# A change to a kernel

A Trainium2 kernel in Tile for eight cores. Each change is traced through the code before it is run; then its result is given, and at the end why.

## The inputs

From the reference program:

~~~python
D_MODEL = 1024
BATCH = 1
SEQ = 256
DEPTH = 2
EPS = 1e-6
D_FF = 4 * D_MODEL
CONV_CH = D_MODEL // 2
CONV_WIDTH = 31
ATTN_HEAD_DIM = 64
ATTN_HEADS = (D_MODEL // 2) // ATTN_HEAD_DIM
ATTN_WIDTH = ATTN_HEADS * ATTN_HEAD_DIM
MOBA_BLOCK = 256
MOBA_TOP_K = 3
MOBA_Q_CHUNK = 32
AB_IN_WIDTH = 2 * CONV_CH + 3 * ATTN_WIDTH
AB_OUT_WIDTH = CONV_CH + ATTN_WIDTH
LRU_WIDTH = D_MODEL
LRU_HEADS = 8
LRU_BLOCK = LRU_WIDTH // LRU_HEADS
LRU_CONV_WIDTH = 4
LRU_C = 8.0
N_EVEN = (DEPTH + 1) // 2
N_ODD = DEPTH // 2
kernel_name = "hybrid_conformer_moba_rglru_block"
_drawn_inputs = setup_float32
def setup_float32(seed: int = 0) -> dict:
    key = jax.random.key(0)
    ks = iter(jax.random.split(key, 32))
    f32 = jnp.float32
    def nrm(shape, fan_in):
        return jax.random.normal(next(ks), shape, f32) * (fan_in ** -0.5)
    def gain(shape):
        return 1.0 + 0.02 * jax.random.normal(next(ks), shape, f32)
    def bias(shape):
        return 0.01 * jax.random.normal(next(ks), shape, f32)
    x = jax.random.normal(next(ks), (BATCH, SEQ, D_MODEL), f32)
    a_c = jax.random.uniform(next(ks), (N_ODD, LRU_WIDTH), f32, 0.9, 0.999)
    a_base = a_c ** (1.0 / LRU_C)
    lam = jnp.log(a_base) - jnp.log1p(-a_base)
    return {
        "x": x,
        "mix_norm": gain((DEPTH, D_MODEL)),
        "mlp_norm": gain((DEPTH, D_MODEL)),
        "w_up": nrm((DEPTH, D_MODEL, D_FF), D_MODEL),
        "w_down": nrm((DEPTH, D_FF, D_MODEL), D_FF),
        "ab_w_in": nrm((N_EVEN, D_MODEL, AB_IN_WIDTH), D_MODEL),
        "ab_conv_w": nrm((N_EVEN, CONV_WIDTH, CONV_CH), CONV_WIDTH),
        "ab_ln_g": gain((N_EVEN, CONV_CH)),
        "ab_ln_b": bias((N_EVEN, CONV_CH)),
        "ab_w_out": nrm((N_EVEN, AB_OUT_WIDTH, D_MODEL), AB_OUT_WIDTH),
        "c_w_in": nrm((N_ODD, D_MODEL, 2 * LRU_WIDTH), D_MODEL),
        "c_conv_w": nrm((N_ODD, LRU_CONV_WIDTH, LRU_WIDTH), LRU_CONV_WIDTH),
        "c_conv_b": bias((N_ODD, LRU_WIDTH)),
        "c_w_r": nrm((N_ODD, LRU_HEADS, LRU_BLOCK, LRU_BLOCK), LRU_BLOCK),
        "c_b_r": bias((N_ODD, LRU_HEADS, LRU_BLOCK)),
        "c_w_i": nrm((N_ODD, LRU_HEADS, LRU_BLOCK, LRU_BLOCK), LRU_BLOCK),
        "c_b_i": bias((N_ODD, LRU_HEADS, LRU_BLOCK)),
        "c_lambda": lam,
        "c_w_out": nrm((N_ODD, LRU_WIDTH, D_MODEL), LRU_WIDTH),
        "final_norm": gain((D_MODEL,)),
    }
def setup_float32(seed=0):
    import zlib
    import numpy as np
    out = dict(_drawn_inputs(seed))
    spreads = {}
    factors = {'mix_norm': 2.85,
     'ab_ln_g': 14.1,
     'ab_ln_b': 27.884,
     'c_conv_b': 23.405,
     'c_b_r': 64.0,
     'c_b_i': 81.824,
     'final_norm': 23.476,
     'mlp_norm': 5.207}
    for name, (base, spread) in spreads.items():
        noise = np.random.default_rng([zlib.crc32(name.encode()), seed]).standard_normal(out[name].shape)
        drawn = base * np.exp(spread * noise) if base else spread * noise
        out[name] = __import__('jax').numpy.asarray(drawn.astype(out[name].dtype))
    for name, factor in factors.items():
        out[name] = (out[name] * factor).astype(out[name].dtype)
    return out
def setup_inputs():
    return {k: jnp.asarray(v).astype(jnp.bfloat16) for k, v in setup_float32(0).items()}
~~~

## The kernel

This version passes the check below. Lines that stand in the diff are not repeated here, as marked.

~~~python
from concourse import mybir
import concourse.bass as bass
from concourse.masks import make_identity
AF = mybir.ActivationFunctionType
OP = mybir.AluOpType
AX = mybir.AxisListType
BF = mybir.dt.bfloat16
F32 = mybir.dt.float32
MESH = ("core_a", "core_b", "hbm")
GROUPS = [list(range(8))]
EPS = 1e-6
LOG_SET = "natural_log_exp_and_others"
def input_shard_spec():
    return {
        "w_up": (None, None, MESH),
        "w_down": (None, MESH, None),
        "ab_conv_w": (None, None, MESH),
        "ab_w_out": (None, None, "hbm"),
        "c_w_out": (None, None, "hbm"),
        "c_conv_w": (None, None, MESH),
        "c_conv_b": (None, MESH),
        "c_w_r": (None, MESH, None, None),
        "c_b_r": (None, MESH, None),
        "c_w_i": (None, MESH, None, None),
        "c_b_i": (None, MESH, None),
        "c_lambda": (None, MESH),
    }
def kernel(tc, ins, outs):
    with tc.sbuf_pool(name="sb", bufs=1) as sb, tc.psum_pool(name="ps", bufs=1) as psp:
        with tc.manual_schedule():
            body(tc, ins, outs, sb, psp)
def body(tc, ins, outs, sb, psp):
    nc = tc.nc
    V, S, P, T = nc.vector, nc.scalar, nc.gpsimd, nc.tensor
    out = outs[0]
    def st(shape, dt, name):
        return sb.tile(shape, dt, name=name)
    def bank(shape, dt, b, name):
        return psp.tile(shape, dt, name=name, tag="bank%d" % b)
    xs = st([128, 2, 1024], BF, "xs")
    nc.sync.dma_start(out=xs[:, 0, :], in_=ins["x"][0, 0:128, :])
    nc.scalar.dma_start(out=xs[:, 1, :], in_=ins["x"][0, 128:256, :])
# ... lines 43 to 50 stand in the diff
    half = pid % 2
    pidv = nc.vector.partition_id()
    halfv = pidv % 2
    win = st([128, 8, 5, 64], BF, "win")
# ... lines 55 to 61 stand in the diff
    xo = st([64, 512], BF, "xo")
    nc.sync.dma_start(out=xo[:], in_=ins["x"][0, bass.ds((pid // 2) * 64, 64), bass.ds(half * 512, 512)])
    wo0 = st([128, 8, 512], BF, "wo0")
    for h in (1, 0):
        for q in range(2):
            nc.sync.dma_start(
                out=wo0[:, 4 * h + 2 * q : 4 * h + 2 * q + 2, :],
                in_=ins["ab_w_out"][0, 512 * h : 512 * h + 512, :].rearrange("(p b) c -> p b c", b=4)[:, 2 * q : 2 * q + 2, :],
            )
    prC = st([8, 128], BF, "prC")
    nc.sync.dma_start(out=prC[0:4, :], in_=ins["c_conv_w"][0])
    for r, nm in ((4, "c_conv_b"), (7, "c_lambda")):
        nc.sync.dma_start(out=prC[r : r + 1, :], in_=ins[nm][:, :])
    for r, nm in ((5, "c_b_r"), (6, "c_b_i")):
        nc.sync.dma_start(out=prC[r : r + 1, :], in_=ins[nm][:, 0, :])
    wup = [st([128, 8, 512], BF, "wup%d" % i) for i in range(2)]
    wdn = [st([128, 4, 1024], BF, "wdn%d" % i) for i in range(2)]
    cwi = st([128, 8, 2, 128], BF, "cwi")
    wri = st([128, 2, 128], BF, "wri")
    wo1 = st([128, 8, 512], BF, "wo1")
    gf = st([128, 256], BF, "gf")
    gate_n = [0]
    def gate(t):
        P.memset(t, 0.0)
    def load_up(i, k0):
        nc.sync.dma_start(out=wup[i][:, k0 : k0 + 2, :], in_=ins["w_up"][i, 128 * k0 : 128 * k0 + 256, :].rearrange("(k p) c -> p k c", p=128))
    def load_dn(i, f):
        nc.sync.dma_start(out=wdn[i][:, f, :], in_=ins["w_down"][i, 128 * f : 128 * f + 128, :])
    def load_cwi():
        csrc = ins["c_w_in"][0].rearrange("(k p) (g c) -> p k g c", p=128, g=2)
        for g in (1, 0):
            for q in range(2):
                nc.sync.dma_start(out=cwi[:, 4 * q : 4 * q + 4, g, :], in_=csrc[:, 4 * q : 4 * q + 4, g, bass.ds(pid * 128, 128)])
        nc.sync.dma_start(out=wri[:, 0, :], in_=ins["c_w_r"][0, 0])
        nc.sync.dma_start(out=wri[:, 1, :], in_=ins["c_w_i"][0, 0])
    def load_wo1():
        for q in range(4):
            nc.sync.dma_start(out=wo1[:, 2 * q : 2 * q + 2, :], in_=ins["c_w_out"][0, 256 * q : 256 * q + 256, :].rearrange("(r p) c -> p r c", p=128))
    def load_gf():
        for q in range(4):
            nc.sync.dma_start(
                out=gf[32 * q : 32 * q + 32, :],
                in_=ins["final_norm"][256 * q : 256 * q + 256].partition_broadcast(32),
            )
    zc = st([64, 4, 2, 64], BF, "zc")
    ya = st([64, 4, 2, 64], BF, "ya")
# ... lines 108 to 114 stand in the diff
    cx = st([128, 4, 8, 2, 32], BF, "cx")
    r2 = st([128, 32], F32, "r2")
    rb2 = st([128, 8, 32], F32, "rb2")
# ... lines 118 to 124 stand in the diff
        cx_sems = cc.sems[len(shared) - 1 :]
        def send(dst, src, pat, kind="rearrange", **kw):
            send_to(dst[:], sem_of[id(dst)], src, pat, kind, **kw)
        def send_to(dst, s, src, pat, kind="rearrange", **kw):
            inc = cc.remote_dma_broadcast_einops(dst, src, remote_sem=s, **{kind: pat}, **kw)
            cc.wait_inc(s, inc, acquire=[dst])
        idb = st([128, 128], BF, "idb")
        make_identity(nc, idb[:])
        onesb = st([128, 128], BF, "onesb")
        V.memset(onesb[:], 1.0)
        wrm = st([128, 512], BF, "wrm")
        V.memset(wrm[:], 0.0)
        nwarm = [0]
        def warm(n, cols=256):
            nwarm[0] += 1
            pwm = bank([128, 512], F32, 7, "pwm%d" % nwarm[0])
            for _ in range(n):
                T.matmul(pwm[:, 0:cols], onesb[:], wrm[:, 0:cols], start=True, stop=True)
        epst = st([128, 1], F32, "epst")
        V.memset(epst[:], EPS)
        nhalf = st([128, 2], F32, "nhalf")
        V.memset(nhalf[:], -0.5)
        quart = st([128, 1], F32, "quart")
        V.memset(quart[:], 0.25)
        stab = st([128, 8], F32, "stab")
        for h in range(8):
            V.memset(stab[:, h : h + 1], 2.0 ** -(h + 1))
        slope = st([128, 1], F32, "slope")
        V.tensor_copy(slope[:], stab[:, bass.ds(pidv, 1)])
        idf = st([128, 128], F32, "idf")
        V.tensor_copy(idf[:], idb[:])
        id2 = st([128, 64], F32, "id2")
        V.tensor_scalar(id2[0:64, :], idf[0:64, 0:64], 0.5, None, op0=OP.mult)
        V.tensor_scalar(id2[64:128, :], idf[64:128, 64:128], 0.5, None, op0=OP.mult)
        dist = st([128, 384], F32, "dist")
        P.iota(dist[:, 0:128], [[1, 128]], base=0, channel_multiplier=-1, allow_small_or_imprecise_dtypes=True)
        P.iota(dist[:, 128:384], [[1, 256]], base=-128, channel_multiplier=-1, allow_small_or_imprecise_dtypes=True)
        bias0 = st([128, 384], BF, "bias0")
        V.tensor_scalar(bias0[:], dist[:], slope[:], None, op0=OP.mult)
        bias = st([128, 384], BF, "bias")
        P.affine_select(bias[:, 0:128], bias0[:, 0:128], [[-1, 128]], OP.is_ge, -1e30, base=0, channel_multiplier=1)
        P.affine_select(bias[:, 128:384], bias0[:, 128:384], [[-1, 256]], OP.is_ge, -1e30, base=128, channel_multiplier=1)
        onesf = st([128, 128], F32, "onesf")
        P.memset(onesf[:], 1.0)
        onel = st([128, 128], BF, "onel")
        P.memset(onel[:], 1.0 / 512)
        z2 = st([128, 288], BF, "z2")
# ... lines 172 to 226 stand in the diff
            T.matmul(pvg[:], win[:, k, 0:2, :], xt[:, k, :], start=(n == 0), stop=(n == 7))
        prb = bank([128, 256], F32, 6, "prb")
        for i in range(2):
            T.matmul(prb[:, 128 * i : 128 * i + 128], onesf[:], dg[:, i, :], start=True, stop=True)
        rbx = st([128, 256], F32, "rbx")
        S.copy(rbx[:], prb[:])
        pqk = bank([128, 256], F32, 4, "pqk")
        for k in range(8):
            T.matmul(pqk[:], win[:, k, 2:4, :], xt[:, k, :], start=(k == 0), stop=(k == 7))
        psc = bank([128, 384], F32, 5, "psc")
        gt = st([64, 256], F32, "gt")
        V.tensor_tensor(gt[:], pvg[64:128, :], rbx[64:128, :], op=OP.mult)
        S.activation(gt[:], gt[:], AF.Tanh, scale=0.5)
        vt = st([64, 256], F32, "vt")
        V.tensor_tensor(vt[:], pvg[0:64, :], rbx[0:64, :], op=OP.mult)
        qT = st([64, 256], BF, "qT")
        kT = st([64, 256], BF, "kT")
        for h in range(2):
            hs_ = slice(128 * h, 128 * h + 128)
            V.scalar_tensor_tensor(z2[0:64, 30 + 128 * h : 158 + 128 * h], gt[:, hs_], 1.0, vt[:, hs_], op0=OP.add, op1=OP.mult)
            V.scalar_tensor_tensor(z2[64:128, 29 + 128 * h : 157 + 128 * h], gt[:, hs_], 1.0, vt[:, hs_], op0=OP.add, op1=OP.mult)
        V.scalar_tensor_tensor(qT[:], pqk[0:64, :], 0.125, rbx[0:64, :], op0=OP.mult, op1=OP.mult)
        V.tensor_tensor(kT[:], pqk[64:128, :], rbx[64:128, :], op=OP.mult)
        T.matmul(psc[:, 0:128], idb[:], bias[:, 0:128], start=True, stop=False, skip_group_check=True)
        T.matmul(psc[:, 128:384], idb[:], bias[:, 128:384], start=False, stop=False, skip_group_check=True)
        pv = bank([128, 2, 64], F32, 2, "pv")
        for i in range(2):
            for k in range(8):
                T.matmul(pv[:, i, :], xt[:, k, 128 * i : 128 * i + 128], win[:, k, 4, :], start=(k == 0), stop=(k == 7))
        vb = st([128, 2, 64], BF, "vb")
# ... lines 257 to 262 stand in the diff
            a = src[:].rearrange("p (s t) -> p s t", s=2).unsqueeze(2).broadcast_to([64, 2, 2, 64])
            if eng is S:
                S.copy(d, a)
            else:
                V.tensor_copy(d, a)
        for h in range(2):
            for j in range(16):
                T.matmul(pcv[h][:], dd[:, j, :], z2[:, 128 * h + 2 * j : 128 * h + 2 * j + 128], start=(j == 0), stop=(j == 15))
            dup_half(zc, pcv[h], h, (V, S)[h])
        T.matmul(psc[:, 128:384], qT[:, 128:256], kT[:], start=False, stop=True, skip_group_check=True)
# ... lines 273 to 279 stand in the diff
        rs = st([128, 2], F32, "rs")
        pe = st([128, 384], BF, "pe")
        sl = (slice(0, 128), slice(128, 384))
        for i in (1, 0):
            V.tensor_reduce(nmx[:, i : i + 1], psc[:, sl[i]], axis=AX.X, op=OP.max, negate=True)
            S.activation(pe[:, sl[i]], psc[:, sl[i]], AF.Exp, bias=nmx[:, i : i + 1], accum_out=sm[:, i : i + 1])
        warm(6)
        zsq = st([128, 4, 64], BF, "zsq")
        V.tensor_tensor(zsq[:], zcr[:], zcr[:], op=OP.mult)
        pst = bank([128, 2, 64], F32, 2, "pst")
        pst2 = bank([128, 64], F32, 6, "pst2")
        for b in range(4):
            T.matmul(pst[:, 0, :], onel[:], zcr[:, b, :], start=(b == 0), stop=(b == 3))
        for b in range(4):
# ... lines 294 to 300 stand in the diff
        rstd = st([128, 64], F32, "rstd")
        def bc_b(ap):
            return ap.unsqueeze(1).broadcast_to([128, 4, 64])
        def probs(i):
            V.tensor_scalar(pe[:, sl[i]], pe[:, sl[i]], rs[:, i : i + 1], None, op0=OP.mult)
# ... lines 306 to 311 stand in the diff
        V.tensor_tensor(var[:], pst2[:], var[:], op=OP.subtract)
        V.reciprocal(rs[:, 0:1], sm[:, 0:1])
        V.tensor_scalar(var[:], var[:], 0.0, None, op0=OP.max)
        probs(0)
# ... lines 316 to 386 stand in the diff
            for n in range(4):
                for f in range(4):
                    mm(f, n)
            x1 = own_x1(i)
            sq = st([128, 8, 32], BF, "sq1_%d" % i)
            P.tensor_tensor(sq[:], x1, x1, op=OP.mult)
            for f in range(4):
                for n in range(4, 8):
                    mm(f, n)
                rl = st([128, 256], F32, "rl%d_%d" % (i, f))
                S.activation(rl[:], pz[f][:], AF.Relu)
# ... lines 398 to 406 stand in the diff
                    pd[m] = bank([128, 256], F32, (0, 5, 7, 1, 3, 4, 6, 0)[m], "pd%d_%d" % (i, m))
                T.matmul(pd[m][:], wdn[i][:, f, 128 * m : 128 * m + 128], hid[f][:], start=(f == 0), stop=(f == 3))
            def evac(m):
                src = pd[m][:].rearrange("p (s t) -> p s t", s=8)
                dst = dn[i][m // 2][:, :, m % 2, :]
                if m % 2 == 0:
                    S.copy(dst, src)
                else:
                    V.tensor_copy(dst, src)
                    send(dr[i][m // 2], dn[i][m // 2][:], "R p S m t -> S p R m t")
            for f in range(4):
                for m in range(4):
                    mm(m, f)
# ... lines 420 to 425 stand in the diff
            V.tensor_tensor(xm[:], x1, bc_m(vv[:], 8), op=OP.mult)
            for m in range(4, 8):
                for f in range(4):
                    mm(m, f)
# ... lines 430 to 460 stand in the diff
        hid, x1, sq = up(0)
        lam = prCT[:, 7:8]
# ... lines 463 to 481 stand in the diff
            prCT[:, 0:4].unsqueeze(2).broadcast_to([128, 4, 128]),
            op=OP.mult,
        )
        sq2 = st([128, 8, 32], BF, "sq2")
        pxr = bank([128, 256], F32, 4, "pxr")
        pg = bank([128, 256], F32, 6, "pg")
        pm2 = bank([128, 32], F32, 0, "pm2")
        def cmm(p):
            for g, ps in ((1, pxr), (0, pg)):
                for k in (2 * p, 2 * p + 1):
                    T.matmul(ps[:], cwi[:, k, g, :], cx[:, p, :, k % 2, :], start=(k == 0), stop=(k == 7))
# ... lines 493 to 510 stand in the diff
        S.activation(r2[:], r2[:], AF.Exp, scale=-0.5)
        S.preload_act_table_set("exp_and_others")
        send(rb2, r2[:], "R p t -> S p R t", "repeat")
        gate(wo1[0:1, 0, 0:1])
        load_wo1()
        for k0 in (0, 4, 2, 6):
            load_up(1, k0)
        load_gf()
        cmm(1)
        cmm(2)
# ... lines 521 to 562 stand in the diff
            V.tensor_copy(
                res1[:, 2 * a : 2 * a + 2, :].rearrange("p m (r t) -> p m r t", r=2),
                cx[:, bass.ds(halfv * 2 + a, 1), bass.ds((pidv // 2) * 2, 2), :, :].rearrange("p o r m t -> p (o m) r t"),
            )
        for k in (0, 4, 2, 6):
            scale_up(1, k, V)
        for k in (1, 5, 3, 7):
            scale_up(1, k, S)
        warm(24)
        out_proj(1, wo1, lambda kt: ycr[:, kt, :], (range(8),), res1)
        gate(wdn[1][0:1, 0, 0:1])
        for f in range(4):
            load_dn(1, f)
        warm(8)
        hid, x3, sq3 = up(1)
        rq, xm = down(1, hid, x3, sq3, lambda m: None)
        pft = bank([128, 256], BF, 4, "pft")
        pms = bank([128, 1], F32, 6, "pms")
        sq4 = st([128, 8, 4, 32], BF, "sq4")
        x4 = st([128, 8, 32], BF, "x4")
        def fin_t(p):
            for mi in range(2):
                T.transpose(pft[32 * p : 32 * p + 32, 128 * mi : 128 * mi + 128], x4[:, 2 * p + mi, :], idb[:])
# ... lines 586 to 614 stand in the diff
~~~

## The check

Each version is built for the chip and then run in the instruction-level simulator with its race detector on. The run must end, and the outputs must be finite and agree with the reference within bounds. A version can fail by a data race, a semaphore race, a deadlock, NaN or inf, wrong values, a read of memory that it has not written, or a refusal by the build. The simulator fills memory that was never written with NaN and refuses most reads of bytes that still belong to an earlier tile. Tile gives a tile its slot at its first write; tiles of one tag take their slots in the order in which the code first writes them, while other ready work may be reordered; a deadlock over slots is found when the kernel is built.

## Change 1, to the kernel above

~~~diff
--- before.py
+++ after.py
@@ -43,8 +43,9 @@
     S.preload_act_table_set("exp_and_others")
     prA = st([16, 128], BF, "prA")
     nc.scalar.dma_start(out=prA[:], in_=ins["mix_norm"][:, :].rearrange("a (k p) -> (a k) p", p=128))
-    prB = st([32, 128], BF, "prB")
+    prB = st([16, 128], BF, "prB")
     V.memset(prB[:], 0.0)
+    prM = st([16, 128], BF, "prM")
     nc.scalar.dma_start(out=prB[0:15, :], in_=ins["ab_conv_w"][0, 0:30, :].rearrange("(j two) c -> j (two c)", two=2))
     nc.scalar.dma_start(out=prB[15:16, 0:64], in_=ins["ab_conv_w"][0, 30:31, :])
     pid = nc.sync.partition_id()
@@ -55,7 +56,7 @@
     wsrc = ins["ab_w_in"][0].rearrange("(k p) (g c) -> p k g c", p=128, g=5)
     for g in (1, 0, 2, 3, 4):
         nc.sync.dma_start(out=win[:, :, g, :], in_=wsrc[:, :, g, bass.ds(pid * 64, 64)])
-    nc.sync.dma_start(out=prB[16:32, :], in_=ins["mlp_norm"][:, :].rearrange("a (k p) -> (a k) p", p=128))
+    nc.sync.dma_start(out=prM[:], in_=ins["mlp_norm"][:, :].rearrange("a (k p) -> (a k) p", p=128))
     lnp = st([128, 2, 4], BF, "lnp")
     nc.sync.dma_start(out=lnp[:, 0, :], in_=ins["ab_ln_g"][0].rearrange("(p b) -> p b", b=4))
     nc.sync.dma_start(out=lnp[:, 1, :], in_=ins["ab_ln_b"][0].rearrange("(p b) -> p b", b=4))
@@ -108,7 +109,7 @@
     zcr = st([128, 4, 64], BF, "zcr")
     yar = st([128, 4, 64], BF, "yar")
     xg = [st([128, 4, 64], BF, "xg%d" % i) for i in range(2)]
-    hx = [[st([128, 8, 2, 64], BF, "hx%d_%d" % (i, p)) for p in range(2)] for i in range(2)]
+    hx = [[st([128, 8, 64], BF, "hx%d_%d" % (i, p)) for p in range(4)] for i in range(2)]
     dn = [[st([128, 8, 2, 32], BF, "dn%d_%d" % (i, p)) for p in range(4)] for i in range(2)]
     dr = [[st([128, 8, 2, 32], BF, "dr%d_%d" % (i, p)) for p in range(4)] for i in range(2)]
     x2b = st([128, 8, 32], BF, "x2b")
@@ -118,7 +119,7 @@
     yc = st([128, 4, 2, 64], BF, "yc")
     ycr = st([128, 8, 64], BF, "ycr")
     fo = st([128, 256], BF, "fo")
-    fr = [st([64, 8, 256], BF, "fr%d" % h) for h in range(2)]
+    fr = [st([32, 8, 256], BF, "fr%d" % q) for q in range(4)]
     shared = [zcr, yar, *hx[0], *hx[1], *dr[0], *dr[1], rb2, ycr, *fr, cx]
     with tc.collective(replica_groups=GROUPS, shared_outs=[t[:] for t in shared], sems=len(shared) + 3) as cc:
         sem_of = {id(t): s for t, s in zip(shared, cc.sems)}
@@ -172,55 +173,66 @@
         P.memset(z2[:], 0.0)
         xp = st([128, 260], BF, "xp")
         P.memset(xp[:], 0.0)
-        ssq = st([128, 2], F32, "ssq")
+        ssq = st([128, 3], F32, "ssq")
         junk0 = st([128, 1024], BF, "junk0")
         junk1 = st([128, 1024], BF, "junk1")
+        S.activation(junk0[:], xs[:, 0, :], AF.Square, scale=1.0 / 32, accum_out=ssq[:, 0:1])
+        S.activation(junk0[:, 0:512], xs[:, 1, 0:512], AF.Square, scale=1.0 / 32, accum_out=ssq[:, 1:2])
         V.scalar_tensor_tensor(
-            junk1[:], xs[:, 1, :], 1.0 / 1024, xs[:, 1, :], op0=OP.mult, op1=OP.mult, accum_out=ssq[:, 1:2]
+            junk1[:, 0:512], xs[:, 1, 512:1024], 1.0 / 1024, xs[:, 1, 512:1024], op0=OP.mult, op1=OP.mult, accum_out=ssq[:, 2:3]
         )
-        S.activation(junk0[:], xs[:, 0, :], AF.Square, scale=1.0 / 32, accum_out=ssq[:, 0:1])
+        rx = st([128, 2], F32, "rx")
+        sse = st([128, 2], F32, "sse")
+        P.tensor_tensor(sse[:, 0:1], ssq[:, 0:1], epst[:], op=OP.add)
+        P.tensor_tensor(rx[:, 0:1], sse[:, 0:1], nhalf[:, 0:1], op=OP.pow)
+        V.scalar_tensor_tensor(sse[:, 1:2], ssq[:, 1:2], EPS, ssq[:, 2:3], op0=OP.add, op1=OP.add)
+        P.tensor_tensor(rx[:, 1:2], sse[:, 1:2], nhalf[:, 0:1], op=OP.pow)
         pxb = [bank([128, 3, 256], BF, b, "px%d" % b) for b in (0, 1, 5)]
         def px(k):
             return pxb[k // 3][:, k % 3, :]
         warm(5)
         prAT = st([128, 16], F32, "prAT")
         ppa = bank([128, 16], BF, 2, "ppa")
-        prBT = st([128, 32], F32, "prBT")
-        ppb = bank([128, 32], BF, 6, "ppb")
-        for i in (1, 0):
+        prBT = st([128, 16], F32, "prBT")
+        ppb = bank([128, 16], BF, 4, "ppb")
+        for i in range(2):
             for k in range(8):
                 T.transpose(px(k)[:, 128 * i : 128 * i + 128], xs[:, i, 128 * k : 128 * k + 128], idb[:])
-            if i == 1:
+            if i == 0:
                 T.transpose(ppa[:], prA[:], idb[0:16, 0:16])
-                warm(1)
+        T.transpose(ppb[:], prB[:], idb[0:16, 0:16])
         V.tensor_copy(prAT[:], ppa[:])
+        V.tensor_copy(prBT[:], ppb[:])
+        warm(4)
         def gmix(a, k):
             return prAT[:, 8 * a + k : 8 * a + k + 1]
         xt = st([128, 8, 256], BF, "xt")
+        dg = st([128, 2, 128], F32, "dg")
         dve_k = (0, 1, 2, 6, 7)
         for k in range(8):
             if k in dve_k:
                 V.tensor_scalar(xt[:, k, :], px(k), gmix(0, k), None, op0=OP.mult)
             else:
                 S.activation(xt[:, k, :], px(k), AF.Copy, scale=gmix(0, k))
-            if k == 1:
-                V.tensor_scalar(ssq[:], ssq[:], EPS, None, op0=OP.add)
-                rx = st([128, 2], F32, "rx")
-                P.tensor_tensor(rx[:], ssq[:], nhalf[:], op=OP.pow)
-        T.transpose(ppb[:], prB[:], idb[0:32, 0:32])
-        V.tensor_copy(prBT[:], ppb[:])
-        dg = st([128, 2, 128], F32, "dg")
-        for i in range(2):
-            V.tensor_scalar(dg[:, i, :], idf[:], rx[:, i : i + 1], None, op0=OP.mult)
+            if k in (1, 2):
+                V.tensor_scalar(dg[:, k - 1, :], idf[:], rx[:, k - 1 : k], None, op0=OP.mult)
         dd = st([128, 16, 64], BF, "dd")
         P.tensor_tensor(
             dd[:],
             id2[:].unsqueeze(1).broadcast_to([128, 16, 64]),
-            prBT[:, 0:16].unsqueeze(2).broadcast_to([128, 16, 64]),
+            prBT[:].unsqueeze(2).broadcast_to([128, 16, 64]),
             op=OP.mult,
         )
         def gmlp(a, k):
-            return prBT[:, 16 + 8 * a + k : 16 + 8 * a + k + 1]
+            return prMT[:, 8 * a + k : 8 * a + k + 1]
+        prMT = st([128, 16], F32, "prMT")
+        def scale_w(w, k, g, eng):
+            if eng is S:
+                S.activation(w, w, AF.Copy, scale=g)
+            else:
+                eng.tensor_scalar(w, w, g, None, op0=OP.mult)
+        def scale_up(i, k, eng):
+            scale_w(wup[i][:, k, :], k, gmlp(i, k), eng)
         korder = (0, 3, 1, 4, 2, 5, 6, 7)
         pvg = bank([128, 256], F32, 3, "pvg")
         for n, k in enumerate(korder):
@@ -257,6 +269,16 @@
         for i in range(2):
             S.activation(vb[:, i, :], pv[:, i, :], AF.Copy, scale=rx[:, i : i + 1])
         S.preload_act_table_set(LOG_SET)
+        pxo = bank([128, 4, 64], BF, 1, "pxo")
+        for k in range(4):
+            T.transpose(pxo[:, k, :], xo[:, 128 * k : 128 * k + 128], idb[0:64, 0:64])
+        ppm = bank([128, 16], BF, 3, "ppm")
+        T.transpose(ppm[:], prM[:], idb[0:16, 0:16])
+        xres = st([128, 4, 64], F32, "xres")
+        S.copy(xres[:], pxo[:])
+        S.copy(prMT[:], ppm[:])
+        lnf = st([128, 2, 4], F32, "lnf")
+        S.copy(lnf[:], lnp[:])
         pcv = [bank([64, 128], F32, b, "pcv%d" % b) for b in (6, 0)]
         def dup_half(dst, src, h, eng):
             d = dst[:, 2 * h : 2 * h + 2, :, :]
@@ -273,7 +295,7 @@
         T.matmul(psc[:, 0:128], qT[:, 0:128], kT[:, 0:128], start=False, stop=True, skip_group_check=True)
         send(zcr, zc[:].rearrange("p s d t -> p (s d) t"), "R (a b) S t -> S (R a) b t", sizes={"b": 4})
         gate(wup[0][0:1, 0, 0:1])
-        for k0 in (0, 4):
+        for k0 in (0, 4, 2, 6):
             load_up(0, k0)
         nmx = st([128, 2], F32, "nmx")
         sm = st([128, 2], F32, "sm")
@@ -294,7 +316,6 @@
             T.matmul(pst2[:], onel[:], zsq[:, b, :], start=(b == 0), stop=(b == 3))
         mu = st([128, 64], F32, "mu")
         var = st([128, 64], F32, "var")
-        lnf = st([128, 2, 4], F32, "lnf")
         ppt = bank([128, 3, 128], BF, 1, "ppt")
         pt = st([128, 3, 128], BF, "pt")
         zd = st([128, 4, 64], F32, "zd")
@@ -306,6 +327,8 @@
             for j in ((1, 2), (0,))[1 - i]:
                 T.transpose(ppt[:, j, :], pe[:, 128 * j : 128 * j + 128], idb[:])
         V.tensor_copy(mu[:], pst[:, 0, :])
+        P.tensor_tensor(zd[:], zcr[:], bc_b(mu[:]), op=OP.subtract)
+        P.tensor_tensor(zd[:], zd[:], lnf[:, 0, :].unsqueeze(2).broadcast_to([128, 4, 64]), op=OP.mult)
         V.reciprocal(rs[:, 1:2], sm[:, 1:2])
         V.tensor_tensor(var[:], mu[:], mu[:], op=OP.mult)
         probs(1)
@@ -316,71 +339,54 @@
         S.activation(rstd[:], var[:], AF.Ln, bias=epst[:])
         S.activation(rstd[:], rstd[:], AF.Exp, scale=-0.5)
         S.preload_act_table_set("silu_and_others")
-        V.tensor_copy(lnf[:], lnp[:])
         V.tensor_copy(pt[:], ppt[:])
-        V.tensor_tensor(zd[:], zcr[:], bc_b(mu[:]), op=OP.subtract)
+        warm(4)
         po = [bank([64, 128], F32, b, "po%d" % b) for b in (3, 4)]
         T.matmul(po[1][:], vb[:, 0, :], pt[:, 1, :], start=True, stop=False)
         T.matmul(po[1][:], vb[:, 1, :], pt[:, 2, :], start=False, stop=True)
         T.matmul(po[0][:], vb[:, 0, :], pt[:, 0, :], start=True, stop=True)
-        V.tensor_tensor(zd[:], zd[:], lnf[:, 0, :].unsqueeze(2).broadcast_to([128, 4, 64]), op=OP.mult)
-        dup_half(ya, po[1], 1, V)
-        dup_half(ya, po[0], 0, V)
+        dup_half(ya, po[1], 1, S)
+        dup_half(ya, po[0], 0, S)
         send(yar, ya[:].rearrange("p s d t -> p (s d) t"), "R (a b) S t -> S (R a) b t", sizes={"b": 4})
-        gate(wup[0][0:1, 2, 0:1])
-        for k0 in (2, 6):
-            load_up(0, k0)
-        load_dn(0, 0)
+        gate(wdn[0][0:1, 0, 0:1])
+        for f in (0, 1):
+            load_dn(0, f)
         V.tensor_tensor(zd[:], zd[:], bc_b(rstd[:]), op=OP.mult)
         V.tensor_tensor(zd[:], zd[:], lnf[:, 1, :].unsqueeze(2).broadcast_to([128, 4, 64]), op=OP.add)
         ycv = st([128, 4, 64], BF, "ycv")
         S.activation(ycv[:], zd[:], AF.Silu)
-        pxo = bank([128, 4, 64], BF, 6, "pxo")
-        for k in range(4):
-            T.transpose(pxo[:, k, :], xo[:, 128 * k : 128 * k + 128], idb[0:64, 0:64])
-        xres = st([128, 4, 64], F32, "xres")
-        V.tensor_copy(xres[:], pxo[:])
-        warm(10)
-        def scale_w(w, k, g, eng):
-            if eng is S:
-                S.activation(w, w, AF.Copy, scale=g)
-            else:
-                eng.tensor_scalar(w, w, g, None, op0=OP.mult)
-        def scale_up(i, k, eng):
-            scale_w(wup[i][:, k, :], k, gmlp(i, k), eng)
+        for k in (0, 4):
+            scale_up(0, k, V)
+        warm(6)
         def out_proj(i, w, rhs_of, groups, res, before=None):
-            pw = [bank([128, 2, 64], F32, (0, 5)[p], "pw%d_%d" % (i, p)) for p in range(2)]
+            pw = [bank([128, 64], F32, (0, 5, 2, 4)[m], "pw%d_%d" % (i, m)) for m in range(4)]
             for gi, grp in enumerate(groups):
                 if gi and before:
                     before()
-                for p in range(2):
+                for m in range(4):
                     for n, kt in enumerate(grp):
-                        for mi in range(2):
-                            m = 2 * p + mi
-                            first = gi == 0 and n == 0 and mi == 0
-                            last = gi == len(groups) - 1 and n == len(grp) - 1
-                            T.matmul(
-                                pw[p][:, mi, :], w[:, kt, 128 * m : 128 * m + 128], rhs_of(kt),
-                                start=first, stop=last, skip_group_check=True,
-                            )
+                        T.matmul(
+                            pw[m][:], w[:, kt, 128 * m : 128 * m + 128], rhs_of(kt),
+                            start=(gi == 0 and n == 0), stop=(gi == len(groups) - 1 and n == len(grp) - 1),
+                        )
                     if gi == len(groups) - 1:
-                        V.tensor_tensor(xg[i][:, 2 * p : 2 * p + 2, :], pw[p][:], res[:, 2 * p : 2 * p + 2, :], op=OP.add)
-                        send(hx[i][p], xg[i][:, 2 * p : 2 * p + 2, :], "R p m t -> S p R m t", "repeat")
+                        V.tensor_tensor(xg[i][:, m, :], pw[m][:], res[:, m, :], op=OP.add)
+                        send(hx[i][m], xg[i][:, m, :], "R p t -> S p R t", "repeat")
         def own_x1(i):
-            x1 = st([128, 2, 2, 2, 32], F32, "x1_%d" % i)
-            for p in range(2):
-                V.tensor_copy(x1[:, :, p, :, :], hx[i][p][:, bass.ds((pidv // 2) * 2, 2), :, bass.ds(halfv * 32, 32)])
-            return x1[:].rearrange("p a b c t -> p (a b c) t")
+            x1 = st([128, 2, 4, 32], F32, "x1_%d" % i)
+            for m in range(4):
+                V.tensor_copy(x1[:, :, m, :], hx[i][m][:, bass.ds((pidv // 2) * 2, 2), bass.ds(halfv * 32, 32)])
+            return x1[:].rearrange("p a m t -> p (a m) t")
         def up(i):
             pz = [bank([128, 256], F32, (1, 3, 4, 6)[f], "pz%d_%d" % (i, f)) for f in range(4)]
             hid = [st([128, 256], BF, "hid%d_%d" % (i, f)) for f in range(4)]
-            ks = [(0, 0, 0), (1, 0, 0), (4, 1, 0), (5, 1, 0), (2, 0, 1), (3, 0, 1), (6, 1, 1), (7, 1, 1)]
+            ks = [(0, 0), (4, 1), (1, 0), (5, 1), (2, 0), (6, 1), (3, 0), (7, 1)]
             def mm(f, n):
-                k, c, p = ks[n]
+                k, c = ks[n]
                 T.matmul(
                     pz[f][:],
                     wup[i][:, k, 128 * f : 128 * f + 128],
-                    hx[i][p][:, c::2, k % 2, :],
+                    hx[i][k % 4][:, c::2, :],
                     start=(n == 0),
                     stop=(n == 7),
                 )
@@ -398,9 +404,6 @@
                 V.scalar_tensor_tensor(hid[f][:], pz[f][:], 0.0, rl[:], op0=OP.max, op1=OP.mult)
             return hid, x1, sq
         def down(i, hid, x1, sq, extra):
-            pm = bank([128, 32], F32, 2, "pm%d" % i)
-            for k in range(8):
-                T.matmul(pm[:], onesb[:], sq[:, k, :], start=(k == 0), stop=(k == 7))
             pd = {}
             def mm(m, f):
                 if f == 0:
@@ -420,6 +423,9 @@
             vv = st([128, 32], F32, "vv%d" % i)
             rq = st([128, 32], F32, "rq%d" % i)
             xm = st([128, 8, 32], F32, "xm%d" % i)
+            pm = bank([128, 32], F32, 2, "pm%d" % i)
+            for k in range(8):
+                T.matmul(pm[:], onesb[:], sq[:, k, :], start=(k == 0), stop=(k == 7))
             for m in range(4):
                 evac(m)
             V.tensor_scalar(vv[:], pm[:], 1.0 / 1024, EPS, op0=OP.mult, op1=OP.add)
@@ -430,31 +436,32 @@
                 evac(m)
                 if m == 5:
                     V.reciprocal(rq[:], vv[:])
-                extra(m)
+                if m < 7:
+                    extra(m)
             return rq, xm
-        def reduce_start(i, p, xm):
+        def reduce_piece(i, p, xm):
             psu = bank([128, 2, 32], F32, (2, 5, 1, 3)[p], "psu%d_%d" % (i, p))
-            T.matmul(psu[:], idf[:], xm[:, 2 * p : 2 * p + 2, :], start=True, stop=False)
+            if p == 3:
+                T.matmul(psu[:], idf[:], xm[:, 2 * p : 2 * p + 2, :], start=True, stop=False)
+            for r in range(8):
+                T.matmul(psu[:], idb[:], dr[i][p][:, r, :, :], start=(p < 3 and r == 0), stop=(p == 3 and r == 7))
+            if p < 3:
+                T.matmul(psu[:], idf[:], xm[:, 2 * p : 2 * p + 2, :], start=False, stop=True)
             return psu
-        def reduce_piece(i, p, psu):
-            for r in range(8):
-                T.matmul(psu[:], idb[:], dr[i][p][:, r, :, :], start=False, stop=(r == 7))
         def bc_m(ap, n):
             return ap.unsqueeze(1).broadcast_to([128, n, 32])
         def rhs0(kt):
             return ycv[:, kt, :] if kt < 4 else yar[:, kt - 4, :]
         out_proj(0, wo0, rhs0, ((4, 5, 6, 7), (0, 1, 2, 3)), xres, lambda: warm(6))
-        gate(wdn[0][0:1, 1, 0:1])
-        for f in (1, 2, 3):
+        gate(wdn[0][0:1, 2, 0:1])
+        for f in (2, 3):
             load_dn(0, f)
         load_cwi()
-        for k in (0, 4, 2, 6):
-            scale_up(0, k, V)
-        for k in (1, 5, 3, 7):
-            scale_up(0, k, S if k in (1, 3) else V)
+        for k in (1, 5, 2, 6, 3, 7):
+            scale_up(0, k, S if k in (5, 3) else V)
         S.preload_act_table_set(LOG_SET)
         prCT = st([128, 8], F32, "prCT")
-        ppc = bank([128, 8], BF, 2, "ppc")
+        ppc = bank([128, 8], BF, 1, "ppc")
         T.transpose(ppc[:], prC[:], idb[0:8, 0:8])
         V.tensor_copy(prCT[:], ppc[:])
         warm(8)
@@ -463,19 +470,18 @@
         ch = st([128, 4], F32, "ch")
         bh = st([128, 2], F32, "bh")
         dc = st([128, 4, 128], BF, "dc")
+        V.tensor_scalar(ch[:, 0:1], lam, -1.0, 0.0, op0=OP.mult, op1=OP.max)
+        V.scalar_tensor_tensor(ch[:, 1:2], lam, -1.0, lam, op0=OP.mult, op1=OP.min)
+        V.tensor_scalar(bh[:], prCT[:, 5:7], 0.5, None, op0=OP.mult)
+        S.activation(ch[:, 2:3], ch[:, 1:2], AF.Exp)
+        S.activation(ch[:, 2:3], ch[:, 2:3], AF.Ln, bias=1.0)
         def extra0(m):
-            for k in (2 * m - 8, 2 * m - 7):
-                scale_w(cwi[:, k, :, :], k, gmix(1, k), (S, V)[k % 2])
-            if m == 6:
-                V.tensor_scalar(ch[:, 0:1], lam, -1.0, 0.0, op0=OP.mult, op1=OP.max)
-                V.scalar_tensor_tensor(ch[:, 1:2], lam, -1.0, lam, op0=OP.mult, op1=OP.min)
-                V.tensor_scalar(bh[:], prCT[:, 5:7], 0.5, None, op0=OP.mult)
-                S.activation(ch[:, 2:3], ch[:, 1:2], AF.Exp)
-                S.activation(ch[:, 2:3], ch[:, 2:3], AF.Ln, bias=1.0)
-            if m == 7:
-                V.tensor_tensor(ch[:, 2:3], ch[:, 2:3], ch[:, 0:1], op=OP.add)
-                V.tensor_scalar(ch[:, 3:4], ch[:, 2:3], -4.0, None, op0=OP.mult)
+            ks = ((0, 1, 2), (3, 4, 5), (6, 7))[m - 4]
+            for k in ks:
+                scale_w(cwi[:, k, :, :], k, gmix(1, k), S if k in (1, 4) else V)
         rq, xm = down(0, hid, x1, sq, extra0)
+        V.tensor_tensor(ch[:, 2:3], ch[:, 2:3], ch[:, 0:1], op=OP.add)
+        V.tensor_scalar(ch[:, 3:4], ch[:, 2:3], -4.0, None, op0=OP.mult)
         P.tensor_tensor(
             dc[:],
             idf[:].unsqueeze(1).broadcast_to([128, 4, 128]),
@@ -493,18 +499,17 @@
         def smm(p):
             for k in (2 * p, 2 * p + 1):
                 T.matmul(pm2[:], onesb[:], sq2[:, k, :], start=(k == 0), stop=(k == 7))
-        psus = [reduce_start(0, p, xm) for p in range(4)]
-        warm(2)
         for p in range(4):
-            reduce_piece(0, p, psus[p])
-            if p:
-                smm(p - 1)
+            psu = reduce_piece(0, p, xm)
+            if p >= 2:
+                smm(p - 2)
             if p < 3:
                 warm(1)
             ms = slice(2 * p, 2 * p + 2)
-            V.tensor_tensor(x2b[:, ms, :], psus[p][:], bc_m(rq[:], 2), op=OP.mult)
+            V.tensor_tensor(x2b[:, ms, :], psu[:], bc_m(rq[:], 2), op=OP.mult)
             send_to(cx[:, p], cx_sems[p], x2b[:, ms, :], "R p m t -> S p R m t", "repeat")
             S.activation(sq2[:, ms, :], x2b[:, ms, :], AF.Square, scale=1.0 / 32)
+        smm(2)
         cmm(0)
         smm(3)
         S.activation(r2[:], pm2[:], AF.Ln, bias=epst[:])
@@ -521,42 +526,55 @@
         cmm(3)
         warm(3)
         rbf = rb2[:].rearrange("p r t -> p (r t)")
-        V.tensor_tensor(xp[:, 3:259], pxr[:], rbf, op=OP.mult)
-        pc4 = bank([128, 256], F32, 2, "pc4")
-        for j in range(4):
-            T.matmul(pc4[:], dc[:, j, :], xp[:, j : j + 256], start=(j == 0), stop=(j == 3))
         gh = st([128, 256], F32, "gh")
-        V.scalar_tensor_tensor(gh[:], pg[:], 0.5, rbf, op0=OP.mult, op1=OP.mult)
         xc = st([128, 256], BF, "xc")
-        V.tensor_scalar(xc[:], pc4[:], prCT[:, 4:5], None, op0=OP.add)
-        pri = [bank([128, 256], F32, b, "pri%d" % b) for b in (5, 1)]
-        for j in range(2):
-            T.matmul(pri[j][:], wri[:, j, :], xc[:], start=True, stop=True)
         gs = st([128, 256], F32, "gs")
-        P.tensor_tensor(gs[:], gh[:], gh[:], op=OP.mult)
-        C0 = 2.0 * 0.7978845608028654
-        P.tensor_scalar(gs[:], gs[:], C0 * 4 * 0.044715, C0, op0=OP.mult, op1=OP.add)
-        P.tensor_tensor(gs[:], gs[:], gh[:], op=OP.mult)
         sg = st([128, 2, 256], F32, "sg")
         aa = st([128, 256], F32, "aa")
         a2 = st([128, 256], F32, "a2")
         mt = st([128, 256], F32, "mt")
         ix = st([128, 256], F32, "ix")
         gg = st([128, 256], BF, "gg")
-        hs = st([128, 256], BF, "hs")
-        S.activation(sg[:, 0, :], pri[0][:], AF.Tanh, scale=0.5, bias=bh[:, 0:1])
-        S.activation(aa[:], sg[:, 0, :], AF.Exp, scale=ch[:, 3:4], bias=ch[:, 3:4])
-        S.activation(sg[:, 1, :], pri[1][:], AF.Tanh, scale=0.5, bias=bh[:, 1:2])
-        S.activation(gs[:], gs[:], AF.Tanh)
+        hs = [st([128, 128], (F32, BF)[h], "hs%d" % h) for h in range(2)]
+        pc4 = [bank([128, 128], F32, b, "pc4_%d" % b) for b in (2, 0)]
+        pri = [bank([128, 2, 128], F32, b, "pri%d" % b) for b in (5, 1)]
+        C0 = 2.0 * 0.7978845608028654
+        C1 = C0 * 4 * 0.044715
+        H = (slice(0, 128), slice(128, 256))
+        for h in range(2):
+            V.tensor_tensor(xp[:, 3 + 128 * h : 131 + 128 * h], pxr[:, H[h]], rbf[:, H[h]], op=OP.mult)
+            for j in range(4):
+                T.matmul(pc4[h][:], dc[:, j, :], xp[:, j + 128 * h : j + 128 * h + 128], start=(j == 0), stop=(j == 3))
+        V.scalar_tensor_tensor(gh[:], pg[:], 0.5, rbf, op0=OP.mult, op1=OP.mult)
+        P.tensor_tensor(gs[:], gh[:], gh[:], op=OP.mult)
+        for h in range(2):
+            V.tensor_scalar(xc[:, H[h]], pc4[h][:], prCT[:, 4:5], None, op0=OP.add)
+            for j in range(2):
+                T.matmul(pri[h][:, j, :], wri[:, j, :], xc[:, H[h]], start=True, stop=True)
+        warm(24)
+        for h in range(2):
+            S.activation(sg[:, 0, H[h]], pri[h][:, 0, :], AF.Tanh, scale=0.5, bias=bh[:, 0:1])
+            S.activation(sg[:, 1, H[h]], pri[h][:, 1, :], AF.Tanh, scale=0.5, bias=bh[:, 1:2])
+            S.activation(aa[:, H[h]], sg[:, 0, H[h]], AF.Exp, scale=ch[:, 3:4], bias=ch[:, 3:4])
+            if h == 0:
+                V.scalar_tensor_tensor(gs[:], gs[:], C0 / C1, gh[:], op0=OP.add, op1=OP.mult)
+            V.scalar_tensor_tensor(ix[:, H[h]], sg[:, 1, H[h]], 1.0, xc[:, H[h]], op0=OP.add, op1=OP.mult)
+            V.tensor_tensor(a2[:, H[h]], aa[:, H[h]], aa[:, H[h]], op=OP.mult)
+            if h == 0:
+                S.activation(gs[:], gs[:], AF.Tanh, scale=C1)
         S.preload_act_table_set("sqrt_and_others")
-        V.tensor_tensor(a2[:], aa[:], aa[:], op=OP.mult)
-        V.scalar_tensor_tensor(ix[:], sg[:, 1, :], 1.0, xc[:], op0=OP.add, op1=OP.mult)
-        S.activation(mt[:], a2[:], AF.Sqrt, scale=-0.25, bias=quart[:])
         V.scalar_tensor_tensor(gg[:], gs[:], 1.0, gh[:], op0=OP.add, op1=OP.mult)
-        V.tensor_tensor(ix[:], ix[:], mt[:], op=OP.mult)
-        V.tensor_tensor_scan(hs[:], aa[:], ix[:], 0.0, op0=OP.mult, op1=OP.add)
-        dup = lambda t: t[:].rearrange("p (s t) -> p s t", s=4).unsqueeze(2).broadcast_to([128, 4, 2, 64])
-        V.tensor_tensor(yc[:], dup(hs), dup(gg), op=OP.mult)
+        for h in range(2):
+            S.activation(mt[:, H[h]], a2[:, H[h]], AF.Sqrt, scale=-0.25, bias=quart[:])
+        dup = lambda t: t.rearrange("p (s t) -> p s t", s=2).unsqueeze(2).broadcast_to([128, 2, 2, 64])
+        for h in range(2):
+            V.tensor_tensor(ix[:, H[h]], ix[:, H[h]], mt[:, H[h]], op=OP.mult)
+        for h in range(2):
+            V.tensor_tensor_scan(
+                hs[h][:], aa[:, H[h]], ix[:, H[h]], 0.0 if h == 0 else hs[0][:, 127:128], op0=OP.mult, op1=OP.add
+            )
+        for h in range(2):
+            V.tensor_tensor(yc[:, 2 * h : 2 * h + 2, :, :], dup(hs[h][:]), dup(gg[:, H[h]]), op=OP.mult)
         send(ycr, yc[:].rearrange("p s d t -> p (s d) t"), "R p S t -> S p R t")
         res1 = st([128, 4, 64], F32, "res1")
         for a in range(2):
@@ -586,29 +604,25 @@
         def fin_s(p):
             for m in (2 * p, 2 * p + 1):
                 T.matmul(pms[:], sq4[:, m, :, :], onesb[:, 0:1], start=(m == 0), stop=(m == 7))
-        psus = [reduce_start(1, p, xm) for p in range(4)]
-        warm(2)
         for p in range(4):
-            reduce_piece(1, p, psus[p])
-            if p:
-                fin_t(p - 1)
-                fin_s(p - 1)
+            psu = reduce_piece(1, p, xm)
+            if p >= 2:
+                fin_t(p - 2)
+                fin_s(p - 2)
             ms = slice(2 * p, 2 * p + 2)
-            V.tensor_tensor(x4[:, ms, :], psus[p][:], bc_m(rq[:], 2), op=OP.mult)
+            V.tensor_tensor(x4[:, ms, :], psu[:], bc_m(rq[:], 2), op=OP.mult)
             S.activation(sq4[:, ms, :, :], x4[:, ms, :].unsqueeze(2).broadcast_to([128, 2, 4, 32]), AF.Square, scale=1.0 / 32)
-        fin_t(3)
-        fin_s(3)
+        for p in (2, 3):
+            fin_t(p)
+            fin_s(p)
         rf = st([128, 1], F32, "rf")
         S.activation(rf[:], pms[:], AF.Sqrt, bias=epst[:])
         V.reciprocal(rf[:], rf[:])
         V.scalar_tensor_tensor(fo[:], pft[:], rf[:], gf[:], op0=OP.mult, op1=OP.mult)
-        for h in range(2):
-            send(fr[h], fo[64 * h : 64 * h + 64, :], "R p c -> S p R c", "repeat")
-        for h in range(2):
-            for q in range(2):
-                eng = (nc.sync, nc.scalar)[q]
-                c0 = 512 * h + 256 * q
-                eng.dma_start(
-                    out=out[0, :, c0 : c0 + 256].rearrange("(r t) c -> t r c", t=32),
-                    in_=fr[h][32 * q : 32 * q + 32, :, :],
-                )
+        for q in range(4):
+            send(fr[q], fo[32 * q : 32 * q + 32, :], "R p c -> S p R c", "repeat")
+        for q in range(4):
+            (nc.sync, nc.scalar)[q % 2].dma_start(
+                out=out[0, :, 256 * q : 256 * q + 256].rearrange("(r t) c -> t r c", t=32),
+                in_=fr[q][:],
+            )
~~~

### Trace

1. Hunks in order.
- `prB` shrinks to 16 rows; new `prM` takes `mlp_norm`.
- `hx` becomes four tiles [128,8,64] per layer. `fr` becomes four tiles [32,8,256]. `shared` and its semaphores grow.
- `ssq` gets three columns and new `sse`. `rx`, `ppb` (bank 4), `dg`, `prMT` and `scale_w` move or change.
- `pxo` moves to bank 1, `ppm` takes bank 3, and `xres`, `prMT`, `lnf` are copied on `S`.
- The `wup[0]` and `wdn[0]` loads regroup. `zd` work moves partly to `P`, and `dup_half(ya, ...)` moves to `S`.
- `out_proj` uses banks (0,5,2,4). `own_x1` and `up` are re-indexed; `pm` moves later in `down`.
- `reduce_start` folds into `reduce_piece`. `ppc` goes to bank 1, and the `ch` and `cwi` work moves.
- The LRU part is halved: `pc4` (2,0), `pri` (5,1), `hs` a list.
- The tail lags by two pieces, with four sends and four stores.

2. `prB`: does row 15 keep unwritten bytes? `V.memset(prB[:], 0.0)` covers all 16 rows, and the DMAs fill 0:15 and 15:16 columns 0:64. `prBT` is [128,16], broadcast to [128,16,64], matching `dd`. `prM` is fully written: 2 × 8 rows of 128. Closed.

3. Semaphores. `shared` holds 2 + 4 + 4 + 4 + 4 + 1 + 1 + 4 + 1 = 25 tiles, so `sems` is 28. `cx_sems = cc.sems[len(shared) - 1 :]` takes 24..27, four for `cx_sems[p]`, p = 0..3. The others get 0..23 by `zip`. Each `hx`, `dr` and `fr` tile is sent once on its own semaphore, so no wait counts two streams. The Trainium skill gives 256 semaphores per NeuronCore. `fr` adds 8 KiB per partition, while the large printed tiles come to well below 208 KiB.

4. RMS statistics. `S` writes `ssq[:, 0:1]` from row block 0 and `ssq[:, 1:2]` from columns 0:512 of block 1; `V` writes `ssq[:, 2:3]` from 512:1024. Scale 1/32 squared equals 1/1024, as on `V`. `sse[:, 0:1]` adds `epst`, and `sse[:, 1:2]` adds `EPS` and both halves. Both go through `nhalf[:, 0:1]` into `rx`. `epst`, `nhalf` and `idf` are written earlier. `dg[:, k - 1, :]` runs for k = 1, 2, giving columns 0 and 1 once each before `prb` reads them.

5. PSUM tags up to attention: does a tile take a bank whose last reader is later in the code?
- Bank 4: `ppb`, read by the `prBT` copy, then `pqk`, then `po[1]`.
- Bank 1: `px1`, read by `S` for k = 3..5, then `pxo` (read by `xres`), then `ppt`.
- Bank 3: `pvg`, last read by `vt`, then `ppm` (read by `prMT`), then `po[0]`.
- Bank 6: `prb`, `pcv[0]`, `pst2`.
- Bank 2: `ppa`, `pv`, `pst`.

Every reader stands before the next first write, so the waits point backwards only. The transposes are BF into BF tiles, and `GpSimd` gets no PSUM operand.

6. LayerNorm. `P` subtracts `mu` after `V.tensor_copy(mu[:], pst[:, 0, :])`, then multiplies by `lnf`, which `S.copy(lnf[:], lnp[:])` wrote earlier. `V` then applies `rstd` and the bias in the old arithmetic order. Can `P` block a send that another core needs? `zcr` is sent before this `P` work, and the wait is only on `zcr`; `yar` follows later. No cross-core cycle results.

7. Loads. `load_up(0, k0)` for 0, 4, 2, 6 covers k = 0,1,4,5,2,3,6,7. `load_dn` covers f = 0,1, then 2,3; each gate byte lies in a slice loaded right after it, so the zero is overwritten under a tracked dependence. `scale_up(0, ...)` runs for 0, 4, then 1, 5, 2, 6, 3, 7: each once. `prMT` is written before all of them, and `gmlp(1, 7)` is column 15.

8. `out_proj`: m = 0..3 each own one bank, with `start` at `gi == 0 and n == 0` and `stop` at the end of the second group. Four groups are open at once in four different banks, so none clears another's bits. Bank 4 was `po[1]`, read by `dup_half`; bank 5 was `psc`, read by both Exps; bank 0 was `pcv[1]`; bank 2 was `pst`.

9. Indexing. Sender R places [128,64] at `hx[i][m][:, R, :]`. `ks` pairs k = 0 with c = 0 and k = 4 with c = 1; the last is (7, 1) reading `hx[i][3][:, 1::2, :]`, that is 4 × 64 = 256 columns. Thus c = k // 4 and m = k % 4. `x1` is [2,4,32], flattened as k = 4a + m, the order `sq` and `xm` expect.

10. `down` banks: `pd` 0..3 take 0, 5, 7, 1, last read by `xg`, nothing (warm), and `hid[0]`. `pm` takes 2 after `pw` 2. `pd` 4..7 take 3, 4, 6, 0, the last after `evac(0)`. `extra0` covers k 0..2, 3..5, 6..7 at m = 4, 5, 6, and m = 7 is excluded by `if m < 7`: eight slices, each scaled once. `ch[:, 2:3]` gets Exp and Ln under `LOG_SET` before the add and the -4 factor; `ch`, `bh` and `lam` exist by then.

11. `reduce_piece`: for p = 0..2 `start` is at r = 0 and the `idf` matmul closes; for p = 3 `idf` opens and r = 7 closes. One opening and one closing in each case. `psu` banks 2, 5, 1, 3 follow `pm`, `pd` 1, 3, 4, all read. `smm` runs 0, 1 in the loop, then 2, 3; k = 0 first and 7 last. `pm2` is complete before the Ln.

12. LRU halves. h = 0 writes `xp` 3..130, and its taps read 0..130. h = 1 writes 131..258, and its taps read 128..258, all written. `pri[h]` holds two one-matmul groups in disjoint columns; by the Trainium skill the second `first_mm` clears bits, not data, and neither group accumulates further. `gs`: (gh² + C0/C1)·gh with Tanh scale C1 gives C1·gh³ + C0·gh, the old argument. The table is still `exp_and_others` there, and Sqrt follows its own preload.

13. Is the scan carry right? Half 0 writes F32 `hs[0]`, and half 1 starts from `hs[0][:, 127:128]`. The Trainium skill says that, with no semaphore between two consecutive VectorE ops, a [P,1] scalar that the first wrote is read stale by the second. Tile tracks this write and read of one tile and orders it. `dup` gives [128,2,2,64], matching `yc[:, 2 * h : 2 * h + 2, :, :]`.

14. Tail. `fin_t` and `fin_s` run 0, 1, 2, 3, each after its `x4` and `sq4`. `fo` rows 32q..32q+31 hold columns 256q.. of the output. `fr[q]` starts at partition 0, and the store reads [32,8,256] into t r c. The old send already moved partition 64 to 0.

15. The second layer's banks also close: `pw` 0, 5, 2, 4 follow `pc4`, `pri[0]`, `pc4`, `pxr`; `pft` 4 and `pms` 6 follow `pd` 5 and 6.

16. No step left a fault. The riskiest new access is the half-1 scan reading `hs[0][:, 127:128]`, closed by the F32 `hs[0]` written whole by the preceding scan under a tracked dependence. Next is the `hx[i][k % 4][:, c::2, :]` indexing, closed by `ks`. The remaining doubt is builder limits on the larger collective, which no printed line shows being exceeded. The forecast is a pass.

Verdict before the run: it passes the check (chance of passing: 85 in 100).

### Result

The version passed the check.

## Why change 1 passed

A near version deadlocked:

~~~text
concourse.bass_interp.DeadlockException: Deadlock detected!
Tile pwm6_525 (needed by I-526, InstMatmult from kernel.py::143) is waiting for a slot of tag 'bank7' of pool 'ps' (bufs=1); all of that tag's slots are held by pw0_3_508.
If the tiles on a line above must be live at the same time, raise bufs= for their tag or give some of them another tag.
Core 0, ins I-527, InstMatmult from kernel.py::143 deadlocked waiting for instruction I-526, InstMatmult from kernel.py::143 to start in instruction I-527
Core 0, ins I-528, InstMatmult from kernel.py::143 deadlocked waiting for instruction I-527, InstMatmult from kernel.py::143 to start in instruction I-528
[cut]
~~~

From that version to this one:

~~~diff
--- before.py
+++ after.py
@@ -360,5 +360,5 @@
         warm(6)
         def out_proj(i, w, rhs_of, groups, res, before=None):
-            pw = [bank([128, 64], F32, (0, 5, 2, 7)[m], "pw%d_%d" % (i, m)) for m in range(4)]
+            pw = [bank([128, 64], F32, (0, 5, 2, 4)[m], "pw%d_%d" % (i, m)) for m in range(4)]
             for gi, grp in enumerate(groups):
                 if gi and before:
~~~

The place most easily broken is the bank given to the fourth `out_proj` accumulator. In the passing version the four tiles sit in `(0, 5, 2, 4)[m]`. Layer 0 passes `lambda: warm(6)` as `before`, and it runs when `gi` is 1. By then every `pw` tile has received its first matmuls from group `(4, 5, 6, 7)`, yet none is finished. `warm` takes `bank([128, 512], F32, 7, ...)`, the single slot of tag `bank7`. No `pw` holds that bank, so the warm matmuls run and the second group follows.

The near version put the fourth tile in bank 7. The message shows the result: `pwm6_525` waits for the slot held by `pw0_3_508`. That tile is freed only after its second-group matmuls and the `V.tensor_tensor(xg[i][:, m, :], ...)` read, and those matmuls stand after the warm matmuls in TensorE's program. Each waits on the other.

The rule comes from the code (`manual_schedule`, `bufs=1`, one tag per bank) and the message: where TensorE is held to the written order, a tile that TensorE first writes between two parts of an open accumulation must not share its tag. Bank 4 is free here: `po[1]` was read by `dup_half(ya, po[1], 1, S)`, and its next tile, `pz[2]`, is first written after `out_proj`.

On a chip. No chip run of this version is shown, and a pass in the simulator leaves that open.

The trace in hindsight. The forecast was right. Step 8 decided it: four accumulators open at once in four different banks, each with its earlier tile named, and the readers named for banks 4 and 5. It did not run the `before` callback between the two groups, whose `warm(6)` takes bank 7; that was the real slot risk, and bank 4 avoids it. Step 5 stopped at attention and step 10 touched warm tiles only in passing.

The pass settles for the simulator the doubt in step 16 about builder limits on the larger collective: 28 semaphores were accepted. Step 3 leaned on a space estimate without a total.

To carry over. When an accumulator moves to another single-slot PSUM tag, list every tile first written while its accumulation is still open, callbacks such as `before` included, and check that none uses that tag.
